# A change to a kernel

A Trainium2 kernel in raw Bass. Each change is traced through the code before it is run; then its result is given, and at the end why.

## The inputs

From the reference program:

~~~python
D_MODEL = 1024
BATCH = 1
SEQ = 256
DEPTH = 2
N_EVEN = (DEPTH + 1) // 2
N_ODD = DEPTH // 2
DIFF_HEADS = 4
DIFF_QK_DIM = 64
DIFF_V_DIM = 2 * DIFF_QK_DIM
ATTN_Q_BLOCK = 128
MOBA_HEADS = 4
MOBA_HEAD_DIM = 128
MOBA_BLOCK = 256
MOBA_TOPK = 3
MOBA_Q_CHUNK = 64
DIFF_QK_W = DIFF_HEADS * 2 * DIFF_QK_DIM
DIFF_V_W = DIFF_HEADS * DIFF_V_DIM
MOBA_W = MOBA_HEADS * MOBA_HEAD_DIM
HY_IN_W = 2 * DIFF_QK_W + DIFF_V_W + 3 * MOBA_W
HY_MIX_W = DIFF_V_W + MOBA_W
GLA_HEADS = 4
GLA_K_W = D_MODEL // 2
GLA_V_W = D_MODEL
GLA_DK = GLA_K_W // GLA_HEADS
GLA_DV = GLA_V_W // GLA_HEADS
GLA_GATE_RANK = 16
GLA_GATE_NORM = 16.0
GLA_CHUNK = 64
GLA_IN_W = 2 * GLA_K_W + 2 * GLA_V_W + GLA_GATE_RANK
D_FF = 4 * D_MODEL
ROPE_THETA = 10000.0
LN_EPS = 1e-5
RMS_EPS = 1e-5
DEEPNORM_ALPHA = (2 * DEPTH) ** 0.25
DEEPNORM_BETA = (8 * DEPTH) ** -0.25
N_MIXERS = 2
N_ATTN_LAYERS = (DEPTH + 1) // 2
N_POOL_LAYERS = DEPTH // 2
GRID_W = 64
EPS = 1e-6
HEAD_DIM = 64
N_KV_HEADS = 4
def setup_inputs(seed=0):
    out = dict(first_inputs(seed))
    for name, value in second_inputs(seed + 1).items():
        if name != "x":
            out[name + "_2"] = value
    return out
def setup_inputs(seed=0):
    import zlib
    import numpy as np
    out = dict(_drawn_inputs(seed))
    spreads = {}
    factors = {'diff_subln': 8.0,
     'gla_b_gate': 8.0,
     'gla_norm': 8.0,
     'attn_norm_2': 3.687,
     'attn_q_gain_2': 8.0,
     'attn_k_gain_2': 7.687,
     'xattn_norm_2': 7.551,
     'mem_norm_2': 5.282,
     'ffn_conv_b_2': 2.941}
    for name, (base, spread) in spreads.items():
        noise = np.random.default_rng([zlib.crc32(name.encode()), seed]).standard_normal(out[name].shape)
        drawn = base * np.exp(spread * noise) if base else spread * noise
        out[name] = jnp.asarray(drawn.astype(out[name].dtype))
    for name, factor in factors.items():
        out[name] = (out[name] * factor).astype(out[name].dtype)
    return out
~~~

## The kernel

This version passes the check below. Parts that the changes do not touch are left out, as marked.

~~~python
from contextlib import ExitStack
import numpy as np
import concourse.bass as bass
from concourse import mybir
from concourse.alu_op_type import AluOpType as ALU
ACT = mybir.ActivationFunctionType
AX = mybir.AxisListType.X
F32 = mybir.dt.float32
F32R = mybir.dt.float32r
BF16 = mybir.dt.bfloat16
U8 = mybir.dt.uint8
P = 128
D = 1024
T = 256
TT = T // P
# ... lines 16 to 30 left out
CH = 512
# ... lines 32 to 38 left out
C_IDENT = 0
# ... lines 40 to 45 left out
A_NAT = 0
# ... lines 47 to 50 left out
QK_SQ, QK_TMP, QK_P, QK_PT = 3072, 4096, 3072, 4096
# ... lines 52 to 60 left out
        self.s0, self.f0, self.r0 = Stage.slabs, Stage.frees, Stage.readies
# ... lines 62 to 67 left out
def plan():
    Stage.slabs = Stage.frees = Stage.readies = 0
    st = {}
# ... lines 71 to 95 left out
    for name, stage in st.items():
        if name in PREPS:
            stage.prep = PREPS.index(name)
    return st, Stage.slabs
# ... lines 100 to 106 stand in the diff
            "xattn_w_o", "ffn_w_up", "ffn_w_down"]
QK_HEADS = [(16, 4), (0, 8), (8, 8)]
def xn_count(name, t=TT - 1):
    return 2 * XNS.index(name) + t + 1
def x_count(name, t=TT - 1):
    return 2 * XS.index(name) + t + 1
def norm_count(name, t=TT - 1):
    return 2 * NORMS.index(name) + t + 1
def at(i, step, k):
    return k if i is None else i * step + k
def build(nc, d):
    st, S = plan()
    out = d["out"]
    with ExitStack() as ctx:
        def sb(name, shape, dt=F32):
            return ctx.enter_context(nc.sbuf_tensor(name, shape, dt))
        def sem(name):
            return ctx.enter_context(nc.semaphore(name))
# ... lines 125 to 129 left out
        X = sb("X", [P, TT, D])
        xn = sb("xn", [P, TT, D])
# ... lines 132 to 153 left out
        mx = sb("mx", [P, TT, 24])
        nb = sb("nb", [P, TT, 24])
        rs = sb("rs", [P, TT, 24])
        rr = sb("rr", [P, TT, 24])
        qsc = sb("qsc", [P, TT, 2, 16])
        pall = ctx.enter_context(nc.psum_tensor("ps", [P, 8, CH], F32))
        ps = [pall[:, i, :] for i in range(8)]
        xh, xl = xhl[:, :, 0, :], xhl[:, :, 1, :]
        ident = con[:, C_IDENT:C_IDENT + P]
# ... lines 163 to 169 left out
        def ar(col, *dims):
            n = int(np.prod(dims))
            v = arena[:, col:col + n]
            if len(dims) == 2:
                v = v.rearrange("p (a b) -> p a b", b=dims[1])
            elif len(dims) == 3:
                v = v.rearrange("p (a b c) -> p a b c", b=dims[1], c=dims[2])
            return v
# ... lines 178 to 192 left out
        def bank2(b):
            return ps[b].rearrange("p (a t) -> p a t", t=T)
        def bank4(b):
            return ps[b].rearrange("p (a t) -> p a t", t=P)
# ... lines 197 to 203 stand in the diff
            return v.rearrange("p h (n a s) -> p (h n) a s", a=2, s=s)
        raw_loaded = [sem(f"raw_loaded{i}") for i in range(LOWS)]
        wh_ready = sem("wh_ready")
        wl_ready = sem("wl_ready")
        slab_used = sem("slab_used")
        bank_free = sem("bank_free")
        bank_ready = sem("bank_ready")
        tr_done = sem("tr_done")
        xh_done = sem("xh_done")
# ... lines 213 to 233 left out
        xn_ready = sem("xn_ready")
# ... lines 235 to 242 left out
        scores_ready = sem("scores_ready")
        nb_ready = sem("nb_ready")
        exp_done = sem("exp_done")
        moba_free = sem("moba_free")
        diff_w = sem("diff_w")
        pT_ready = sem("pT_ready")
# ... lines 249 to 255 stand in the diff
        hid_sq = sem("hid_sq")
        hid_hi = sem("hid_hi")
        hid_lo = sem("hid_lo")
# ... lines 259 to 282 left out
        fill_done = sem("fill_done")
# ... lines 284 to 293 left out
        HY_PAIRS = []
        for t in range(TT):
            HY_PAIRS += [("diff", t, h) for h in range(4)] + [("moba", t, j) for j in range(2)]
        QK_PAIRS = [("gqa", t, j) for t in range(TT) for j in range(4)]
        XA_PAIRS = [("x", t, j) for j in range(2) for t in range(TT)]
        Q_HY, Q_QK = 0, len(HY_PAIRS)
        Q_XA = [Q_QK + len(QK_PAIRS), Q_QK + len(QK_PAIRS) + len(XA_PAIRS)]
        SCALE = {"diff": 64 ** -0.5, "moba": 128 ** -0.5, "gqa": 64 ** -0.5, "x": 256 ** -0.5}
        HY_FILLS = [(None, 0), (None, 2), ("diff", 0), ("diff", 2)] + [(None, b) for b in (8, 10, 12, 14)]
        QK_FILLS = [(None, b) for b in (8, 10, 0, 2, 4, 6)]
        def cols(kind, j):
            return {"diff": 2 * j, "moba": 8 + 2 * j, "gqa": 4 * j, "x": 2 * j}[kind]
        def key_pairs(kind, j):
            if j < 2:
                return qk[:, 4 + 2 * j:6 + 2 * j, :]
# ... lines 309 to 316 stand in the diff
            return bank2(slot)[:, :, 0:w]
        def gqa_pT(q):
            return qk[:, 12:16, :].rearrange("p a b -> p (a b)") if q % 2 else con[:, C_ROPE_D:C_ALL]
        def out_bank(kind, t, j):
            if kind == "diff":
# ... lines 322 to 329 stand in the diff
        def pbuf(kind):
            return {"diff": (HY_P, HY_PT), "moba": (HY_P, HY_PT), "gqa": (QK_P, QK_PT), "x": (XA_P, XA_PT)}[kind]
        GAINS = ["mem_norm0", "ln_mix_g0", "ln_mix_b0", "ln_ffn_g0", "ln_ffn_b0", "ln_mix_g1", "ln_mix_b1", "ln_ffn_g1", "ln_ffn_b1",
# ... lines 333 to 335 left out
        def _(sp):
# ... lines 337 to 349 left out
            for t in range(TT):
                sp.wait_ge(xn_ready, xn_count("final", t))
                sp.dma_start(out[0, t * P:(t + 1) * P, :], xn[:, t, :]).then_inc(out_done, 16)
            sp.wait_ge(out_done, 16 * TT)
        @block.gpsimd
        def _(pool):
# ... lines 356 to 359 left out
            def small(dst, src):
                nc.gpsimd.dma_start(dst, src).then_inc(small_loaded, 16)
            order = [0]
            def step(ins):
                order[0] += 1
                ins.then_inc(pool_order, 1)
                pool.wait_ge(pool_order, order[0])
            def norm(name, nh, scale, eps, ln=False, col=0):
                for t in range(TT):
                    pool.wait_ge(var_ready, norm_count(name, t))
                    dst = rmem[:, t:t + 1] if name == "mem" else rstd[:, t, col:col + nh]
                    src = mv[:, t, 1:2] if ln else var[:, t, col:col + nh]
# ... lines 372 to 389 left out
            for l in range(2):
                for a in range(4):
                    src = d["ffn_conv_w"][l, a] if a < 3 else d["ffn_conv_b"][l]
# ... lines 393 to 468 left out
        def _(act):
            order = [0]
            def step(ins):
                order[0] += 1
                ins.then_inc(act_order, 1)
                act.wait_ge(act_order, order[0])
# ... lines 475 to 481 left out
            def prep(name, base=0, ts=range(TT)):
                for t in ts:
                    for half in range(2):
                        act.wait_ge(tr_done, 4 * PREPS.index(name) + 2 * t + half + 1)
                        nc.scalar.activation(xh[:, 4 * half:4 * half + 4, t * P:(t + 1) * P], bank4(tr_bank(t, half, base, name)), ACT.Copy)\
                            .then_inc(xh_done, 1)
# ... lines 488 to 502 left out
            def rms_stats(src, w, v, ts=range(TT), junk=xn):
                for t in ts:
                    act.wait_ge(w, v(t))
                    nc.scalar.activation(junk[:, t, :], src[:, t, :], ACT.Square, accum_out=var[:, t, 0:1]).then_inc(var_ready, 1)
            def mem_prep(l):
                for t in range(TT):
                    for half in range(2):
                        act.wait_ge(mem_T, 4 * l + 2 * t + half + 1)
                        nc.scalar.activation(mT[:, 4 * half:4 * half + 4, 0, t * P:(t + 1) * P], bank4(4 + t + 2 * half), ACT.Copy).then_inc(mem_hi, 1)
            def fill_out(gap, k=0):
                i = FILL_GAPS.index(gap) + k
                l, kind, j = FILLS[i]
                act.wait_ge(slab_used, st["fill" + gap].s0 + k + 1)
                if i and i < 4:
                    act.wait_ge(kv_stored, 16 * i)
                dst = ar(XA_V, TT, D)[:, :, j * T:(j + 1) * T] if kind == "v" else xk[:, 2:4, :] if (l, j) == (1, 1) else kv_out
                nc.scalar.activation(dst, bank2(FILL_BANK[i]), ACT.Copy).then_inc(fill_done, 1)
                if i < 4:
                    act.wait_ge(fill_done, i + 1)
                    nc.scalar.dma_start(kv[i], kv_out.rearrange("p a t -> p (a t)")).then_inc(kv_stored, 16)
# ... lines 523 to 542 left out
            def softmax(pairs, q0, beside=None, before=None):
                def copy_pT(q):
                    kind, t, j = pairs[q - q0]
                    if kind != "diff":
                        return
                    w = width(kind, t)
                    act.wait_ge(pT_ready, q + 1)
                    if q >= 2:
                        act.wait_ge(pv_done, q - 1)
                    nc.scalar.activation(ar(HY_PT, 2, CH)[:, q % 2, 0:w], ps[ring(kind) + q % 2][:, 0:w], ACT.Copy).then_inc(wT_copied, 1)
                for q, (kind, t, j) in enumerate(pairs, q0):
                    w = width(kind, t)
                    pa, pt = pbuf(kind)
                    c = cols(kind, j)
# ... lines 557 to 568 stand in the diff
                    if q > q0:
                        copy_pT(q - 1)
                    if beside:
                        beside(q - q0)
            def ffn(name, base):
# ... lines 574 to 576 left out
                def group(g, i=None):
                    up = s0 + 2 * g - 1 if g else s0
                    act.wait_ge(slab_used, at(i, TURN, up + 1))
                    nc.scalar.activation(r[:, g % 2].rearrange("p (a t) -> p a t", t=T), halves(2 * (g % 2))[1], ACT.Copy).then_inc(up_low, 1)
                    act.wait_ge(hid_sq, at(i, TURN // 2, base + g + 1))
                    nc.scalar.activation(hh[:, g % 2, :, :].rearrange("p k t -> p (k t)"), h[:, g % 2, :], ACT.Copy).then_inc(hid_hi, 1)
# ... lines 583 to 597 left out
            def conv(name, l, base, cbase):
# ... lines 599 to 602 left out
                def mid(part, dst, ft, e, i):
                    act.wait_ge(bank_free, at(i, 8, stage.f0 + 4 + e + 1))
                    for a in range(2):
                        f = at(i, 8, ft + a)
                        ins = nc.scalar.activation(dst[:, a, :], u[:, part, a, :], ACT.Identity,
                                                   scale=cw[:, l, 1, bass.ds(f, 1)], bias=cw[:, l, 3, bass.ds(f, 1)])
                    ins.then_inc(conv_mid, 1)
                def group(g, i=None):
                    up = s0 + 3 * g - 1 if g else s0
                    act.wait_ge(slab_used, at(i, 12, up + 1))
                    if g:
                        act.wait_ge(conv_tap, at(i, 16, 2 * (cbase + 2 * g - 1)))
                    nc.scalar.activation(u[:, 0], halves(0)[1], ACT.Copy).then_inc(up_low, 1)
                    mid(0, cg[:, g % 2], 2 * g, 2 * g, i)
                    split(up + LOOKAHEAD, i, 12)
                    act.wait_ge(conv_tap, at(i, 16, 2 * (cbase + 2 * g + 1)))
                    nc.scalar.activation(sg[:, g % 2, :], cg[:, g % 2].rearrange("p a t -> p (a t)"), ACT.Silu).then_inc(gate_act, 1)
                    act.wait_ge(slab_used, at(i, 12, up + 2))
                    if g:
                        act.wait_ge(conv_tap, at(i, 16, 2 * (cbase + 2 * g)))
                    nc.scalar.activation(u[:, 1], halves(2)[1], ACT.Copy).then_inc(up_low, 1)
# ... lines 624 to 651 left out
            nat = ar(A_NAT, TT, 3072)
            def copy_nat(c):
                copy_a(g, (c, 2 * c), lambda t: nat[:, t, c * CH:(c + 1) * CH],
                       scale={0: SCALE["diff"], 2: SCALE["moba"]}.get(c, 1.0))
# ... lines 656 to 724 left out
            for t in range(TT):
# ... lines 726 to 728 left out
                if t == 0:
                    act.wait_ge(lv_ready, 17)
                    nc.scalar.activation(ar(GL_A01, 4, P), bank4(4), ACT.Copy).then_inc(a01_done, 1)
# ... lines 732 to 771 left out
            nat = ar(A_NAT, TT, 1536)
            for c, (h0, nh) in enumerate(QK_HEADS):
                splits(g, 2 * c, 2 * c + 2)
                copy_a(g, (c, 2 * c), lambda t: nat[:, t, QKV_COLS[c]:QKV_COLS[c] + CH], base=4)
                for t in range(TT):
                    e = 2 * c + t
                    act.wait_ge(bank_free, g.f0 + 4 + e + 1)
                    if e >= 2:
                        act.wait_ge(var_ready, norm_count("qk_k", 0) + e - 2)
                    nc.scalar.activation(ar(QK_SQ, 2, CH)[:, e % 2, 0:64 * nh], nat[:, t, 64 * h0:64 * (h0 + nh)], ACT.Square).then_inc(sq_done, 1)
                if c == 1:
                    blocks(8, QK_FILLS, 0, (0,))
            blocks(8, QK_FILLS, 0, (2,))
# ... lines 785 to 792 stand in the diff
            mem_prep(1)
            splits(st["wo"], 1, 2)
            rms_stats(X, x_ready, x_at("wo"), (0,))
            splits(st["wo"], 2, 3)
            rms_stats(X, x_ready, x_at("wo"), (1,))
            for l in range(2):
# ... lines 799 to 806 left out
                def exps_x(k):
                    _, t, j = XA_PAIRS[k]
                    q = Q_XA[l] + k
                    act.wait_ge(nb_ready, q + 1)
                    if k >= 2:
                        act.wait_ge(pT_ready, q - 1)
                    for u in range(2):
                        h = 2 * j + u
                        ins = nc.scalar.activation(ar(XA_P, 2, 2, T)[:, q % 2, u, :], bank2(k % 2)[:, u, :], ACT.Exp,
                                                   bias=nb[:, t, h:h + 1], accum_out=rs[:, t, h:h + 1])
                    ins.then_inc(exp_done, 1)
# ... lines 818 to 863 left out
        def _(dve):
            order = [0]
            def step(ins):
                order[0] += 1
                ins.then_inc(dve_order, 1)
            def sync():
                dve.wait_ge(dve_order, order[0])
# ... lines 871 to 879 left out
            def prep(name, base=0, ts=range(TT)):
                for t in ts:
                    for half in range(2):
                        dve.wait_ge(xh_done, 4 * PREPS.index(name) + 2 * t + half + 1)
                        part = slice(4 * half, 4 * half + 4), slice(t * P, (t + 1) * P)
                        nc.vector.tensor_tensor(xl[:, part[0], part[1]], bank4(tr_bank(t, half, base, name)), xh[:, part[0], part[1]].bitcast(F32),
                                                ALU.subtract).then_inc(bank_free, 1)
# ... lines 887 to 903 left out
            def mem_prep(l):
                for t in range(TT):
                    for half in range(2):
                        dve.wait_ge(mem_hi, 4 * l + 2 * t + half + 1)
                        part = slice(4 * half, 4 * half + 4), slice(t * P, (t + 1) * P)
                        nc.vector.tensor_tensor(mT[:, part[0], 1, part[1]], bank4(4 + t + 2 * half), mT[:, part[0], 0, part[1]].bitcast(F32),
                                                ALU.subtract).then_inc(mem_lo, 1)
# ... lines 911 to 937 left out
            def ln_ffn(l, f):
                w = wait_ffn(st[f"ffn{l}"].s0 + 2 * SQ_GROUPS, f)
                gg, bb = gain(f"ln_ffn_g{l}"), gain(f"ln_ffn_b{l}")
                for t in range(TT):
                    for c in range(2):
                        cs = slice(c * CH, (c + 1) * CH)
                        w(c, t)
                        step(nc.vector.scalar_tensor_tensor(X[:, t, cs], X[:, t, cs], ALPHA, ps[4 + 2 * c + t][:, :], ALU.mult, ALU.add,
                                                            accum_out=lnsum[:, t, c:c + 1]))
# ... lines 947 to 986 left out
            def rms_apply(name, gain_name, src=X, dst=xn, done=xn_ready, ts=range(TT)):
                gg = gain(gain_name)
                for t in ts:
                    dve.wait_ge(rstd_ready, norm_count(name, t))
                    nc.vector.scalar_tensor_tensor(dst[:, t, :], src[:, t, :], rstd[:, t, 0:1], gg, ALU.mult, ALU.mult).then_inc(done, 1)
# ... lines 992 to 1004 left out
            def softmax(pairs, q0, after, first=None):
                def post(q):
                    kind, t, j = pairs[q - q0]
                    w = width(kind, t)
                    if kind == "diff":
                        c = cols(kind, j)
                        p = ar(pbuf(kind)[0], 2, 2, T)[:, q % 2]
                        dve.wait_ge(exp_done, q + 1)
                        step(nc.vector.reciprocal(rr[:, t, c + 1:c + 2], rs[:, t, c + 1:c + 2]))
                        sync()
                        step(nc.vector.scalar_tensor_tensor(rr[:, t, c:c + 1], rs[:, t, c:c + 1], rr[:, t, c + 1:c + 2], lam[:, 2:3],
                                                            ALU.mult, ALU.mult))
                        sync()
                        nc.vector.scalar_tensor_tensor(p[:, 0, 0:w], p[:, 1, 0:w], rr[:, t, c:c + 1], p[:, 0, 0:w],
                                                       ALU.mult, ALU.add).then_inc(diff_w, 1)
                    else:
# ... lines 1021 to 1044 stand in the diff
                        post(q - 1)
                    if q >= q0 + 3:
                        after(q - q0 - 3)
                post(q0 + len(pairs) - 1)
                for k in range(len(pairs) - 3, len(pairs)):
                    after(k)
            def heads_out(dst, src, col, n, w, t):
                return nc.vector.tensor_tensor(dst.rearrange("p (h w) -> p h w", w=w), src.rearrange("p (h w) -> p h w", w=w),
                                               rr[:, t, col:col + n].unsqueeze(2).to_broadcast([P, n, w]), ALU.mult)
# ... lines 1054 to 1064 left out
            def ffn(name, base, lbase):
# ... lines 1066 to 1068 left out
                def group(g, i=None):
                    r2 = r[:, g % 2].rearrange("p (a t) -> p a t", t=T)
                    dve.wait_ge(up_low, at(i, TURN // 2, lbase + g + 1))
                    nc.vector.tensor_tensor(r2, halves(2 * (g % 2))[0], r2, ALU.add).then_inc(bank_free, 1)
                    dve.wait_ge(bank_free, at(i, TURN // 2, stage.f0 + 4 + g + 1))
                    nc.vector.scalar_tensor_tensor(h[:, g % 2, :], r[:, g % 2, :], 0.0, r[:, g % 2, :], ALU.max, ALU.mult).then_inc(hid_sq, 1)
                    dve.wait_ge(hid_hi, at(i, TURN // 2, base + g + 1))
# ... lines 1076 to 1092 left out
            def conv(name, l, base, cbase, lbase):
# ... lines 1094 to 1097 left out
                def sums(part, e, i):
                    dve.wait_ge(up_low, at(i, 8, lbase + e + 1))
# ... lines 1100 to 1149 left out
            nat = ar(A_NAT, TT, 3072)
# ... lines 1151 to 1206 left out
                step(nc.vector.tensor_tensor(dst, bank4(out_bank("diff", t, 0)), rstd[:, t, 0:4].unsqueeze(2).to_broadcast([P, 4, P]), ALU.mult))
# ... lines 1208 to 1305 left out
            nat = ar(A_NAT, TT, 1536)
            def head_sums(c, t):
                h0, nh = QK_HEADS[c]
                dve.wait_ge(sq_done, 2 * TT + 2 * c + t + 1)
                nc.vector.tensor_reduce(var[:, t, h0:h0 + nh], ar(QK_SQ, 2, CH)[:, t, 0:64 * nh].rearrange("p (h w) -> p h w", w=64),
                                        AX, ALU.add).then_inc(var_ready, 1)
# ... lines 1312 to 1342 left out
            for c in (1, 2):
# ... lines 1344 to 1347 left out
                for t in range(TT):
                    dve.wait_ge(bank_free, g.f0 + 4 + 2 * c + t + 1)
# ... lines 1350 to 1357 left out
            def query_scales(name, h0):
                for t in range(TT):
                    dve.wait_ge(rstd_ready, norm_count(name, t))
                    for a, scale in enumerate((SCALE["gqa"], -SCALE["gqa"])):
                        step(nc.vector.tensor_scalar(qsc[:, t, a, h0:h0 + 8], rstd[:, t, h0:h0 + 8], scale, None, ALU.mult))
                sync()
            def after_first():
                blocks(8, QK_FILLS, 4, (5,))
# ... lines 1366 to 1381 stand in the diff
            residual_rms(st["wo"], "xattn0", "xattn_norm0")
            for l in range(2):
                if l == 0:
                    prep("xq0")
                    splits(st["wo"], 3, 4)
# ... lines 1387 to 1389 left out
                def most_x(k):
                    _, t, j = XA_PAIRS[k]
                    dve.wait_ge(scores_ready, Q_XA[l] + k + 1)
                    nc.vector.tensor_reduce(nb[:, t, 2 * j:2 * j + 2], bank2(k % 2), AX, ALU.max, negate=True).then_inc(nb_ready, 1)
                def copy_x(k):
# ... lines 1395 to 1405 stand in the diff
                    if j == 1:
                        ins.then_inc(xn_ready, 1)
                for j in range(3):
# ... lines 1409 to 1431 left out
                else:
                    w = wait_a(st["xo1"])
# ... lines 1434 to 1472 left out
        def _(pe):
            def slab(s, i=None, step=0):
                pe.wait_ge(wl_ready, at(i, step, s + 1))
            def prep(src, w, v, base=0, warm=0, ts=range(TT), pairs=None):
                for t in ts:
                    if t and warm:
                        stay_warm(warm, 4)
                    pe.wait_ge(w, v(t))
                    for half in range(2):
                        for k in range(4):
                            c = (4 * half + k) * P
                            ins = nc.tensor.transpose(ps[tr_bank(t, half, base, pairs)][:, k * P:(k + 1) * P], src[:, t, c:c + P], ident)
                        ins.then_inc(tr_done, 1)
# ... lines 1486 to 1488 left out
            def chunk_a(stage, c, j, free=None, base=0, between=None, x=(xh, xl)):
                for half in range(2):
# ... lines 1491 to 1496 left out
                    for t, ks in ((0, (0, 1)), (1, (0, 1)), (0, (2, 3)), (1, (2, 3))) if s < 2 else [(t, range(4)) for t in range(TT)]:
                        if s < 2 and (t, ks[0]) == (0, 2):
                            slab(s)
                        if half == 0:
                            pe.wait_ge(bank_free, (stage.f0 if free is None else free) + 2 * c + t + 1)
                        if free is None and c == 0:
                            pe.wait_ge(bank_free, stage.f0 + (4 if half else 2 * t + 1))
# ... lines 1504 to 1509 left out
                            ins = nc.tensor.matmul(o, x[1][:, kt, ts], wa[:, k, :], start=False, stop=(kt == KT - 1))
                        if half == 1 and t == 0 and 3 in ks:
                            ins.then_inc(bank_ready, 1)
# ... lines 1513 to 1529 stand in the diff
                                pe.wait_ge(bank_free, stage.f0 + 2 * t + half + 1)
                            wa, wb = pair(s, CH)
                            o = ps[2 * c + t][:, :]
                            for k in range(4):
                                kt = 4 * half + k
                                nc.tensor.matmul(o, xh[:, kt, ts], wa[:, k, :], start=(kt == 0), stop=False)
                                nc.tensor.matmul(o, xh[:, kt, ts], wb[:, k, :], start=False, stop=False)
                                ins = nc.tensor.matmul(o, xl[:, kt, ts], wa[:, k, :], start=False, stop=(kt == KT - 1))
                            if t == 1:
                                ins.then_inc(slab_used, 1)
                        if t == 0:
                            ins.then_inc(bank_ready, 1)
            def mem_prep(l):
                pe.wait_ge(mem_normed, 2 * l + 2)
                for t in range(TT):
                    for half in range(2):
                        for k in range(4):
                            c = (4 * half + k) * P
                            ins = nc.tensor.transpose(ps[4 + t + 2 * half][:, k * P:(k + 1) * P], mem[l][:, t, c:c + P], ident)
                        ins.then_inc(mem_T, 1)
# ... lines 1550 to 1761 left out
            def scores(q, bank, kind, t, j):
                w = width(kind, t)
                if kind == "x":
                    pe.wait_ge(bank_free, st[f"xq{int(q >= Q_XA[1])}"].f0 + 4 + 2 * (j + 1))
                ts = slice(t * P, (t + 1) * P)
                both = score_bank(kind, bank, w)
                if kind in ("diff", "moba"):
                    nc.tensor.matmul(bank2(bank)[:, :, ts], identbf, maskbf.unsqueeze(1).to_broadcast([P, 2, P]), start=True, stop=False, skip_group_check=True)
                if kind == "diff":
                    ins = nc.tensor.matmul(both, qk[:, j, ts], key_pairs(kind, j)[:, :, 0:w], start=False, stop=True, skip_group_check=True)
                elif kind == "gqa":
                    for a in range(2):
                        for u in range(2):
                            hs = slice(64 * u, 64 * u + 64)
                            ins = nc.tensor.matmul(both[:, a, u, :], qk[hs, 2 * j + a, ts], qk[hs, 8 + j, :], start=True, stop=True)
                else:
                    for u in range(2):
                        o = bank2(bank)[:, u, 0:w]
                        if kind == "moba":
                            ins = nc.tensor.matmul(o, qk[:, 8 + 2 * j + u, ts], qk[:, 12 + 2 * j + u, 0:w], start=False, stop=True, skip_group_check=True)
                        else:
                            for k in range(2):
                                b = 2 * (2 * j + u) + k
                                kb = kv_out[:, b, :] if q >= Q_XA[1] and b < 2 else xk[:, b, :]
                                ins = nc.tensor.matmul(o, qk[:, b, ts], kb, start=(k == 0), stop=(k == 1))
                ins.then_inc(scores_ready, 1)
            ndiff = [0]
            copied = [0, 0]
            def probs_T(q, kind, t, j):
                w = width(kind, t)
                p = ar(pbuf(kind)[0], 2, 2, T)[:, q % 2]
                if kind == "diff":
                    ndiff[0] += 1
# ... lines 1795 to 1813 stand in the diff
                if kind == "moba" and t:
# ... lines 1815 to 1842 stand in the diff
                for k, pair in enumerate(pairs):
                    a = k + n - 1
                    if a < len(pairs):
# ... lines 1846 to 1856 stand in the diff
                return lambda t: x_count(name, t)
            def xn_at(name):
                return lambda t: xn_count(name, t)
# ... lines 1860 to 1875 left out
            nat = ar(A_NAT, TT, 3072)
# ... lines 1877 to 1880 left out
            def first_scores(half):
                if half == 0:
                    hy_blocks(range(4, 8))
                    pe.wait_ge(bank_free, st["hy_in"].f0 + 4 + 10)
# ... lines 1885 to 1888 left out
            pe.wait_ge(bank_free, st["hy_in"].f0 + 4 + 12)
# ... lines 1890 to 1902 left out
            pe.wait_ge(bank_free, g.f0 + 5)
            pe.wait_ge(fill_done, 2)
            for t in range(TT):
                nc.tensor.matmul(ps[4 + t][:, :], hlow[:, t * P:(t + 1) * P], wup, start=True, stop=True).then_inc(z_ready, 1)
            slab_wide(g.s0 + 2, 2)
            pe.wait_ge(bank_free, g.f0 + 6)
# ... lines 1909 to 1938 left out
            pe.wait_ge(bank_free, g.f0 + 8)
# ... lines 1940 to 1944 left out
            pe.wait_ge(bank_free, g.f0 + 4 + 5 + 8)
# ... lines 1946 to 1964 left out
            nat = ar(A_NAT, TT, 1536)
# ... lines 1966 to 1968 left out
            for c in range(3):
                if c == 2:
                    qk_blocks(range(2))
                pe.wait_ge(fill_done, 5 + min(c, 1))
                chunk_a(st["qkv"], c, 2 * c, base=4)
            pe.wait_ge(bank_free, st["qkv"].f0 + 4 + 4)
            fill("F")
            qk_blocks(range(2, 4))
            def first_quad():
                pe.wait_ge(blk_act, 4 + 2)
                pe.wait_ge(blk_dve, 4 + 1)
                scores(Q_QK, 0, *QK_PAIRS[0])
# ... lines 1981 to 1988 stand in the diff
                    fill("G", mid=lambda: prep(xn, xn_ready, xn_at("xattn0"), ts=(0,)))
                    prep(xn, xn_ready, xn_at("xattn0"), ts=(1,))
                def scores_x(k):
                    scores(Q_XA[l] + k, k % 2, *XA_PAIRS[k])
                def probs_x(k):
                    probs_T(Q_XA[l] + k, *XA_PAIRS[k])
# ... lines 1995 to 1998 left out
                if l == 0:
                    pe.wait_ge(kv_loaded, 16)
                    pe.wait_ge(fill_done, 9)
# ... lines 2002 to 2015 left out
                values_x(3, lambda: prep(xn, xn_ready, xn_at(f"x_heads{l}"), ts=(0,)))
                if l == 0:
                    project_out(st["xo0"], xn, xn_ready, xn_at("x_heads0"), first=False)
# ... lines 2019 to 2026 stand in the diff
                        keys(st["kv1"].s0 + j, j)
                    M = ar(PO_M, TT, 4 * T)
                    pe.wait_ge(pool_loaded, 32)
                    for t in range(TT):
                        pe.wait_ge(xn_ready, xn_count("pool", t))
# ... lines 2032 to 2039 left out
                    pe.wait_ge(bank_free, st["kv1"].f0 + 2)
# ... lines 2041 to 2052 left out
                    for c in range(2):
                        chunk_a(st["kv1"], c, 2 + 2 * c, free=st["kv1"].f0 - 2, base=4, x=(mT[:, :, 0, :], mT[:, :, 1, :]),
                                between=queries_T if c else None)
# ... lines 2056 to 2089 left out
def slabs(a):
    def cols(w, n0):
        return [w[:, n0:n0 + T].reshape(KT, P, T)]
    def chunk(w, n0):
        return [w[k:k + 4 * P, n0:n0 + CH].reshape(4, P, CH) for k in (0, 4 * P)]
# ... lines 2095 to 2106 left out
    def fills(gap):
        got = []
        for i, g in enumerate(FILL_GAPS):
            if g == gap:
# ... lines 2111 to 2116 stand in the diff
    for c in range(2):
        out += chunk(a["hy_w_out"], c * CH)
    out += fills("A")
# ... lines 2120 to 2127 left out
    for c in range(2):
        out += chunk(a["gla_w_out"], c * CH)
    out += fills("D")
    out += ffn(a["ffn_w1"][1], a["ffn_w2"][1])
    out += fills("E")
    for c in range(3):
# ... lines 2134 to 2140 stand in the diff
            for j in range(2, 4):
                out += cols(a["xattn_w_kv"][l], j * T)
            for c in range(2):
                out += chunk(a["xattn_w_kv"][l], D + c * CH)
# ... lines 2145 to 2166 left out
        for kind in ("mix", "ffn"):
# ... lines 2168 to 2183 left out
~~~

## The check

Each version is built for the chip and then run in the instruction-level simulator with its race detector on. The run must end, and the outputs must be finite and agree with the reference within bounds. A version can fail by a data race, a semaphore race, a deadlock, NaN or inf, wrong values, a read of memory that it has not written, or a refusal by the build. The simulator fills memory that was never written with NaN and refuses most reads of bytes that still belong to an earlier tile.

## Change 1, to the kernel above

~~~diff
--- before.py
+++ after.py
@@ -100,7 +100,7 @@
 NORMS = ["mem", "hy_heads", "ln_mix0", "ln_ffn0", "gla_heads", "ln_mix1", "ln_ffn1", "attn", "qk_k", "qk_q0", "qk_q1",
          "xattn0", "ffn0", "pool", "xattn1", "ffn1", "final"]
 PREPS = ["hy_in", "hy_out", "ffn0", "gla", "gla_out", "ffn1", "qkv", "wo", "xq0", "xo0", "conv0", "xq1", "xo1", "conv1"]
-XNS = ["hy_heads", "gla_heads", "attn", "qk_heads", "xattn0", "x_heads0", "ffn0", "pool", "xattn1", "x_heads1", "ffn1", "final"]
+XNS = ["hy_heads", "gla_heads", "attn", "xattn0", "x_heads0", "ffn0", "pool", "xattn1", "x_heads1", "ffn1", "final"]
 XS = ["mix0", "ffn0", "mix1", "ffn1", "wo", "xo0", "conv0", "pool", "xo1", "conv1"]
 QKV_COLS = [D, 0, CH]
 STREAMED = ["hy_w_in", "hy_w_out", "ffn_w1", "ffn_w2", "gla_w_in", "gla_w_out", "xattn_w_kv", "attn_w_qkv", "attn_w_o", "xattn_w_q",
@@ -197,7 +197,9 @@
         def halves(b):
             return [pall[:, b:b + 2, k * T:(k + 1) * T] for k in range(2)]
         def tr_bank(t, half, base=0, pairs=None):
-            return half if pairs in ("wo", "hy_out") and t == 0 else base + t + 2 * half
+            if pairs == "wo":
+                return 6 + half
+            return half if pairs == "hy_out" and t == 0 else base + t + 2 * half
         def pair(s, n):
             return [v.rearrange("p (k n) -> p k n", n=n) for v in (wh[:, s % RING, :], wl[:, s % LOWS, :])]
         def two(v, s):
@@ -249,7 +251,8 @@
         pT_copied = sem("pT_copied")
         wT_copied = sem("wT_copied")
         pv_done = sem("pv_done")
-        half_out = sem("half_out")
+        p_norm = sem("p_norm")
+        q_copied = sem("q_copied")
         sq_done = sem("sq_done")
         up_low = sem("up_low")
         q_low = sem("q_low")
@@ -309,8 +312,6 @@
             return xn[:, 1, :].rearrange("p (b t) -> p b t", t=T)[:, 2 * (j - 2):2 * (j - 2) + 2, :]
         def ring(kind):
             return 2 if kind in ("x", "gqa") else 3
-        def heads(kind):
-            return 4 if kind == "gqa" else 2
         def score_bank(kind, slot, w):
             if kind == "gqa":
                 return pall[:, 2 * slot:2 * slot + 2, :].rearrange("p u (j s) -> p j u s", s=T)
@@ -322,8 +323,6 @@
                 return 5 if t == 0 else 7
             if kind == "moba":
                 return 6
-            if kind == "gqa":
-                return 6 + j // 2
             return 4 + 2 * t + j
         def width(kind, t):
             return P * (t + 1) if kind in ("diff", "moba") else T
@@ -557,12 +556,10 @@
                     act.wait_ge(nb_ready, q + 1)
                     if q >= 2:
                         act.wait_ge(pT_ready, q - 1)
-                    for u in range(heads(kind)):
+                    for u in range(2):
                         sc = score_bank(kind, (q - q0) % ring(kind), w)
-                        ins = nc.scalar.activation(ar(pa, 2, heads(kind), T)[:, q % 2, u, 0:w], sc[:, u // 2, u % 2, :] if kind == "gqa" else sc[:, u, :], ACT.Exp,
-                                                   bias=nb[:, t, c + u:c + u + 1],
-                                                   scale=qsc[:, t, 0, c + u:c + u + 1] if kind == "gqa" else 1.0,
-                                                   accum_out=rs[:, t, c + u:c + u + 1])
+                        ins = nc.scalar.activation(ar(pa, 2, 2, T)[:, q % 2, u, 0:w], sc[:, u, :], ACT.Exp,
+                                                   bias=nb[:, t, c + u:c + u + 1], accum_out=rs[:, t, c + u:c + u + 1])
                     ins.then_inc(exp_done, 1)
                     if before:
                         before(q - q0)
@@ -785,8 +782,32 @@
             fill_out("F")
             splits(st["fillF"], 0, 1)
             blocks(8, QK_FILLS, 4, (4,))
-            softmax(QK_PAIRS, Q_QK, None, lambda k: fill_out("F", 1) if k == 0 else None)
-            prep("wo", ts=(0,))
+            def exps_q(k):
+                _, t, j = QK_PAIRS[k]
+                q = Q_QK + k
+                act.wait_ge(nb_ready, q + 1)
+                if k >= 2:
+                    act.wait_ge(pT_ready, q - 1)
+                sc = score_bank("gqa", k % 2, T)
+                for u in range(4):
+                    h = 4 * j + u
+                    ins = nc.scalar.activation(ar(QK_P, 2, 4, T)[:, k % 2, u, :], sc[:, u // 2, u % 2, :], ACT.Exp, bias=nb[:, t, h:h + 1],
+                                               scale=qsc[:, t, 0, h:h + 1], accum_out=rs[:, t, h:h + 1])
+                ins.then_inc(exp_done, 1)
+            def copy_q(k):
+                act.wait_ge(pT_ready, Q_QK + k + 1)
+                if k >= 2:
+                    act.wait_ge(tr_done, 4 * PREPS.index("wo") + k // 2)
+                nc.scalar.activation(gqa_pT(k), pall[:, 4:6, :].rearrange("p b s -> p (b s)"), ACT.Copy).then_inc(q_copied, 1)
+            for k in range(len(QK_PAIRS)):
+                exps_q(k)
+                if k == 0:
+                    fill_out("F", 1)
+                else:
+                    copy_q(k - 1)
+                if k == 4:
+                    prep("wo", ts=(0,))
+            copy_q(len(QK_PAIRS) - 1)
             splits(st["fillF"], 1, 2)
             splits(st["wo"], 0, 1)
             prep("wo", ts=(1,))
@@ -1021,24 +1042,13 @@
                         dve.wait_ge(pT_ready, q + 1)
                         if q >= 2:
                             dve.wait_ge(pv_done, q - 1)
-                        if kind == "gqa":
-                            ins = nc.vector.tensor_copy(gqa_pT(q), pall[:, 4:6, :].rearrange("p b s -> p (b s)"))
-                        else:
-                            ins = nc.vector.tensor_copy(ar(pbuf(kind)[1], 2, CH)[:, q % 2, 0:2 * w], ps[ring(kind) + q % 2][:, 0:2 * w])
-                        ins.then_inc(pT_copied, 1)
+                        nc.vector.tensor_copy(ar(pbuf(kind)[1], 2, CH)[:, q % 2, 0:2 * w], ps[ring(kind) + q % 2][:, 0:2 * w]).then_inc(pT_copied, 1)
                 for q, (kind, t, j) in enumerate(pairs, q0):
                     w = width(kind, t)
                     c = cols(kind, j)
                     dve.wait_ge(scores_ready, q + 1)
                     sc = score_bank(kind, (q - q0) % ring(kind), w)
-                    if kind == "gqa":
-                        most = mx[:, t, c:c + 4]
-                        step(nc.vector.tensor_reduce(most.rearrange("p (j u) -> p j u", u=2), sc, AX, ALU.max))
-                        sync()
-                        ins = nc.vector.tensor_tensor(nb[:, t, c:c + 4], most, qsc[:, t, 1, c:c + 4], ALU.mult)
-                    else:
-                        ins = nc.vector.tensor_reduce(nb[:, t, c:c + 2], sc, AX, ALU.max, negate=True)
-                    ins.then_inc(nb_ready, 1)
+                    nc.vector.tensor_reduce(nb[:, t, c:c + 2], sc, AX, ALU.max, negate=True).then_inc(nb_ready, 1)
                     if first and q == q0:
                         first()
                     if q > q0:
@@ -1366,16 +1376,31 @@
                 query_scales("qk_q1", 8)
             query_scales("qk_q0", 0)
             splits(st["fillF"], 0, 1)
-            def qk_heads(t, c):
-                dve.wait_ge(pv_done, Q_QK + 4 * t + 2 * c + 2)
-                step(nc.vector.reciprocal(rr[:, t, 8 * c:8 * c + 8], rs[:, t, 8 * c:8 * c + 8]))
+            def most_q(k):
+                _, t, j = QK_PAIRS[k]
+                dve.wait_ge(scores_ready, Q_QK + k + 1)
+                most = mx[:, t, 4 * j:4 * j + 4]
+                step(nc.vector.tensor_reduce(most.rearrange("p (j u) -> p j u", u=2), score_bank("gqa", k % 2, T), AX, ALU.max))
                 sync()
-                heads_out(xn[:, t, c * CH:(c + 1) * CH], ps[out_bank("gqa", t, 2 * c)][:, :], 8 * c, 8, 64, t).then_inc(xn_ready if c else half_out, 1)
-            softmax(QK_PAIRS, Q_QK, lambda k: qk_heads(k // 4, k % 4 // 2) if k in (1, 3, 5) else None, after_first)
-            prep("wo", ts=(0,))
+                nc.vector.tensor_tensor(nb[:, t, 4 * j:4 * j + 4], most, qsc[:, t, 1, 4 * j:4 * j + 4], ALU.mult).then_inc(nb_ready, 1)
+            def norm_q(k):
+                _, t, j = QK_PAIRS[k]
+                p = ar(QK_P, 2, 4, T)[:, k % 2]
+                dve.wait_ge(exp_done, Q_QK + k + 1)
+                step(nc.vector.reciprocal(rr[:, t, 4 * j:4 * j + 4], rs[:, t, 4 * j:4 * j + 4]))
+                sync()
+                nc.vector.tensor_tensor(p, p, rr[:, t, 4 * j:4 * j + 4].unsqueeze(2).to_broadcast([P, 4, T]), ALU.mult).then_inc(p_norm, 1)
+            for k in range(len(QK_PAIRS)):
+                most_q(k)
+                if k == 0:
+                    after_first()
+                else:
+                    norm_q(k - 1)
+                if k == 5:
+                    prep("wo", ts=(0,))
+            norm_q(len(QK_PAIRS) - 1)
             splits(st["fillF"], 1, 2)
             splits(st["wo"], 0, 1)
-            qk_heads(1, 1)
             mem_apply(1)
             prep("wo", ts=(1,))
             mem_prep(1)
@@ -1395,11 +1420,11 @@
                     q = Q_XA[l] + k
                     dve.wait_ge(pT_ready, q + 1)
                     if k >= 2:
-                        dve.wait_ge(pv_done, q - 1)
+                        dve.wait_ge(pv_done, q - 1 - len(QK_PAIRS))
                     nc.vector.tensor_copy(ar(XA_PT, 2, CH)[:, q % 2, :], ps[2 + q % 2][:, :]).then_inc(pT_copied, 1)
                 def xa_after(t, j):
                     k = XA_PAIRS.index(("x", t, j))
-                    dve.wait_ge(pv_done, Q_XA[l] + k + 1)
+                    dve.wait_ge(pv_done, Q_XA[l] + k + 1 - len(QK_PAIRS))
                     step(nc.vector.reciprocal(rr[:, t, 2 * j:2 * j + 2], rs[:, t, 2 * j:2 * j + 2]))
                     sync()
                     ins = heads_out(xn[:, t, j * CH:(j + 1) * CH], ps[4 + 2 * t + j][:, :], 2 * j, 2, T, t)
@@ -1513,17 +1538,17 @@
                     ins.then_inc(slab_used, 1)
                     if between:
                         between(half)
-            def project_out(stage, src, w, v, between=None, first=True, at_c=0):
+            def project_out(stage, src, w, v, between=None, first=True):
                 if first:
                     prep(src, w, v, ts=(0,))
                 for t in range(TT):
                     ts = slice(t * P, (t + 1) * P)
                     for c in range(2):
                         for half in range(2):
-                            if (t, c, half) == (0, 1, 1):
+                            if src is not None and (t, c, half) == (0, 1, 1):
                                 prep(src, w, v, ts=(1,))
-                            if between and (t, c, half) == (1, at_c, 1):
-                                between()
+                            if between:
+                                between((t, c, half))
                             s = stage.s0 + 2 * c + half
                             slab(s)
                             if c == 0:
@@ -1795,19 +1820,15 @@
                     pe.wait_ge(diff_w, ndiff[0])
                 else:
                     pe.wait_ge(exp_done, q + 1)
-                if kind == "gqa":
-                    p = ar(QK_P, 2, 4, T)[:, q % 2]
-                    if q > Q_QK:
-                        pe.wait_ge(pT_copied, len(HY_PAIRS) - 8 + q - Q_QK)
-                for u in range(1 if kind == "diff" else heads(kind)):
+                for u in range(1 if kind == "diff" else 2):
                     for k in range(w // P):
                         c = u * w + k * P
-                        o = ps[4 + c // CH][:, c % CH:c % CH + P] if kind == "gqa" else ps[ring(kind) + q % 2][:, c:c + P]
+                        o = ps[ring(kind) + q % 2][:, c:c + P]
                         ins = nc.tensor.transpose(o, p[:, u, k * P:(k + 1) * P], ident)
                 ins.then_inc(pT_ready, 1)
             def values(q, kind, t, j, v, mid=None):
                 w = width(kind, t)
-                pT = gqa_pT(q) if kind == "gqa" else ar(pbuf(kind)[1], 2, CH)[:, q % 2]
+                pT = ar(pbuf(kind)[1], 2, CH)[:, q % 2]
                 copied[kind == "diff"] += 1
                 pe.wait_ge(wT_copied if kind == "diff" else pT_copied, copied[kind == "diff"])
                 n = w // P
@@ -1815,28 +1836,44 @@
                     pe.wait_ge(moba_free, 1)
                 if kind == "x" and j == 0:
                     pe.wait_ge(bank_free, st[f"xq{int(q >= Q_XA[1])}"].f0 + 4 + 3 + t)
-                if kind == "gqa" and t and j == 0:
-                    pe.wait_ge(half_out, 1)
-                if kind == "gqa" and t and j == 2:
-                    pe.wait_ge(xn_ready, xn_count("qk_heads", 0))
                 bank = ps[out_bank(kind, t, j)]
-                for u in range(1 if kind == "diff" else heads(kind)):
-                    h = j if kind == "diff" else heads(kind) * j + u
+                for u in range(1 if kind == "diff" else 2):
+                    h = j if kind == "diff" else 2 * j + u
                     if mid and u == 1:
                         mid()
                     if kind == "diff":
                         o, vc, vw = bank[:, j * P:(j + 1) * P], 2048 + j * P, P
                     elif kind == "moba":
                         o, vc, vw = bank[:, h * P:(h + 1) * P], 2560 + h * P, P
-                    elif kind == "gqa":
-                        o, vc, vw = bank[:, (h % 8) * 64:(h % 8 + 1) * 64], 1280 + (h // 4) * 64, 64
                     else:
                         o, vc, vw = bank[:, u * T:(u + 1) * T], h * T, T
                     for k in range(n):
                         c = u * w + k * P
                         ins = nc.tensor.matmul(o, pT[:, c:c + P], v[:, k, vc:vc + vw], start=(k == 0), stop=(k == n - 1))
                 ins.then_inc(pv_done, 1)
-            def attention(pairs, q0, v, started=0, before_last=None, in_last=None, first_values=None):
+            def probs_q(k):
+                pe.wait_ge(p_norm, k + 1)
+                if k:
+                    pe.wait_ge(q_copied, k)
+                p = ar(QK_P, 2, 4, T)[:, k % 2]
+                for u in range(4):
+                    for b in range(TT):
+                        c = u * T + b * P
+                        ins = nc.tensor.transpose(ps[4 + c // CH][:, c % CH:c % CH + P], p[:, u, b * P:(b + 1) * P], ident)
+                ins.then_inc(pT_ready, 1)
+            def values_q(k, v):
+                _, t, j = QK_PAIRS[k]
+                pe.wait_ge(q_copied, k + 2)
+                if t:
+                    pe.wait_ge(bank_free, st["wo"].f0 + 1 + j // 2)
+                for b in range(TT):
+                    for a in range(2):
+                        pT = gqa_pT(k + a).rearrange("p (u b s) -> p u b s", b=TT, s=P)[:, :, b, :]
+                        o = ps[6 + j // 2][64 * a:64 * a + 64, :].rearrange("p (u s) -> p u s", s=P)
+                        vc = 1280 + (j + a) * 64
+                        ins = nc.tensor.matmul(o, v[:, b, vc:vc + 64], pT, start=(b == 0), stop=(b == TT - 1))
+                ins.then_inc(tr_done, 1)
+            def attention(pairs, q0, v, started=0, before_last=None, in_last=None):
                 n = ring(pairs[0][0])
                 for k in range(started, n - 1):
                     scores(q0 + k, k, *pairs[k])
@@ -1846,11 +1883,8 @@
                         scores(q0 + a, a % n, *pairs[a])
                     if before_last and k == len(pairs) - 1:
                         before_last()
-                    if k == 1 and first_values:
-                        first_values()
-                        values(q0, *pairs[0], v)
                     probs_T(q0 + k, *pair)
-                    if k > (1 if first_values else 0):
+                    if k:
                         values(q0 + k - 1, *pairs[k - 1], v)
                 values(q0 + len(pairs) - 1, *pairs[-1], v, in_last)
             def x_at(name):
@@ -1981,8 +2015,34 @@
                 qk_blocks(range(4, 6), bank=4)
             fill("F", 1, mid=first_quad)
             blocks_done(8, QK_FILLS)
-            attention(QK_PAIRS, Q_QK, nat, started=1, first_values=lambda: pe.wait_ge(fill_done, 8), before_last=lambda: prep(xn, xn_ready, xn_at("qk_heads"), ts=(0,), pairs="wo"))
-            project_out(st["wo"], xn, xn_ready, xn_at("qk_heads"), lambda: mem_prep(1), first=False)
+            def scores_q(k):
+                scores(Q_QK + k, k % 2, *QK_PAIRS[k])
+            scores_q(1)
+            probs_q(0)
+            scores_q(2)
+            probs_q(1)
+            scores_q(3)
+            pe.wait_ge(fill_done, 8)
+            values_q(0, nat)
+            probs_q(2)
+            scores_q(4)
+            probs_q(3)
+            scores_q(5)
+            values_q(2, nat)
+            probs_q(4)
+            scores_q(6)
+            probs_q(5)
+            scores_q(7)
+            values_q(4, nat)
+            probs_q(6)
+            def last_pairs(at):
+                if at == (0, 0, 1):
+                    probs_q(7)
+                if at == (0, 1, 0):
+                    values_q(6, nat)
+                if at == (1, 0, 1):
+                    mem_prep(1)
+            project_out(st["wo"], None, None, None, last_pairs, first=False)
             for l in range(2):
                 g = st[f"xq{l}"]
                 if l == 0:
@@ -2019,8 +2079,8 @@
                     fill("H", mid=lambda: prep(xn, xn_ready, xn_at("ffn0"), ts=(0,)))
                     prep(xn, xn_ready, xn_at("ffn0"), ts=(1,))
                 else:
-                    project_out(st["xo1"], xn, xn_ready, xn_at("x_heads1"), first=False, at_c=1,
-                                between=lambda: prep(xn, xn_ready, xn_at("ffn1"), base=4, ts=(0,)))
+                    project_out(st["xo1"], xn, xn_ready, xn_at("x_heads1"), first=False,
+                                between=lambda at: prep(xn, xn_ready, xn_at("ffn1"), base=4, ts=(0,)) if at == (1, 1, 1) else None)
                 conv(f"conv{l}", 2 * SQ_GROUPS + CV_GROUPS * l)
                 if l == 0:
                     for j in range(2):
@@ -2111,6 +2171,7 @@
                 l, kind, j = FILLS[i]
                 got += cols(a["xattn_w_kv"][l], (D if kind == "v" else 0) + j * T)
         return got
+    paired = a["attn_w_o"].reshape(2, 2, 4, 64, D).transpose(0, 2, 1, 3, 4).reshape(D, D)
     out = []
     for n0 in (0, 512, 1536, 2048, 1024, 2560):
         out += chunk(a["hy_w_in"], n0)
@@ -2134,7 +2195,7 @@
         out += chunk(a["attn_w_qkv"], QKV_COLS[c])
     out += fills("F")
     for c in range(2):
-        out += chunk(a["attn_w_o"], c * CH)
+        out += chunk(paired, c * CH)
     out += fills("G")
     for l in range(2):
         if l:
~~~

### Trace

1. Hunks in order.
- `XNS` drops "qk_heads": later `xn_count` values fall by 2.
- `tr_bank`: "wo" maps to bank `6 + half` for both t.
- `half_out` removed; `p_norm`, `q_copied` added. `heads` and the gqa `out_bank` removed.
- ACT `softmax` loses gqa; new `exps_q`, `copy_q` (banks 4-5 into `gqa_pT`), with `prep("wo", ts=(0,))` at k == 4.
- DVE `softmax` loses gqa; new `most_q`, `norm_q` (in place on `QK_P`), with `prep("wo", ts=(0,))` at k == 5; `qk_heads` removed.
- `copy_x`, `xa_after`: `pv_done` targets lowered by 8.
- PE: `project_out` calls `between` at every (t, c, half); `probs_T`, `values` lose gqa; new `probs_q`, `values_q` (banks 6, 7, increments `tr_done`); a hand-written PE order.
- Host: rows of `attn_w_o` permuted into `paired`.

2. Counts. `Q_QK` = 12, `Q_XA[0]` = 20. `PREPS.index("wo")` = 7, so `tr_done` stands at 28 before the stage. `values_q(0, 2, 4, 6)` raise it to 29..32, the four increments the two removed PE `prep` calls gave; "xq0" still starts at 32. `scores_ready`, `nb_ready`, `exp_done`, `pT_ready` still get 8 each. `pv_done` loses 8: the first cross pair makes 13, and `xa_after` with k = 0 waits 20 + 1 - 8 = 13. `pT_copied` loses 8 increments and PE's `copied[0]` loses 8 calls. `xn_ready` loses 2, as `XNS` does. Other `pv_done` waits in the cross attention, if any, are left out.

3. Is there a cycle around ACT's early `prep`? ACT order: exps 0, fill_out, exps 1, copy 0, exps 2, copy 1, exps 3, copy 2, exps 4, copy 3, prep(t 0), exps 5. The prep waits `tr_done` 29 and 30. 30 comes from `values_q(2)`, which waits `q_copied` 4, given by copy 3 just before. PE before it runs `probs_q(3)` (`p_norm` 4, from `norm_q(3)`, after `most_q(4)`, after `scores_q(4)`, issued earlier) and `scores_q(5)`. Nothing needs exps 5, so it proceeds. DVE's prep at k == 5 follows `norm_q(4)` (exps 4, done) and waits `xh_done` 29, 30 from that ACT prep. `values_q(4)` waits `q_copied` 6 and `bank_free` f0 + 1; copy 5 needs `probs_q(5)`, issued before it. `values_q(6)` waits `q_copied` 8; copy 7 needs `probs_q(7)`, issued at (0, 0, 1), and `tr_done` 28 + 3 = 31 from `values_q(4)`. `probs_q(7)` precedes `slab(s0 + 1)`, and needs `norm_q(7)`, which DVE runs before its splits. Every wait can be met on the printed lines.

4. Score banks 0-3. `scores_q(k + 2)` overwrites slot k % 2, read by `most_q(k)` and `exps_q(k)`. It follows `probs_q(k)`, which waits `p_norm` k + 1, behind `exp_done`, behind `nb_ready`. That holds for k = 0 (`probs_q(0)`, `scores_q(2)`) through k = 5 (`probs_q(5)`, `scores_q(7)`). `project_out` writes bank 0 at (0, 0, 0) after `probs_q(6)`, so slot 0 is read out. Bank 2 (slot 1, pair 7) is written at (0, 1, 0), after `probs_q(7)` waited `p_norm` 8.

5. `QK_P`. `exps_q(k)` rewrites half k % 2 after `pT_ready` q - 1, which counts `probs_q(k - 2)`: k = 2, q = 14, wait 13, made by `probs_q(0)`. `norm_q(k - 2)` precedes that transpose. In `norm_q` the reciprocal is followed by `sync()` before `rr` is read.

6. Banks 4-5. `probs_q(k)` waits `q_copied` k, so copy k - 1 has finished. `probs_q(0)` has no such wait; the old `probs_T` for q = `Q_QK` had none either, and stood behind `blocks_done(8, QK_FILLS)`, which is kept; its body is left out. `mem_prep(1)` writes banks 4-7 at (1, 0, 1): `values_q(6)` waited `q_copied` 8, and the c == 0 waits on `bank_free` f0 + 3 and f0 + 4 cover banks 6 and 7. At (1, 0, 1), though, `between` runs before the wait for f0 + 4; only f0 + 3 (bank 6) has been waited when `mem_prep(1)` is issued.

7. Following that gap. `mem_prep(1)` writes `ps[4 + t + 2 * half]`: banks 4, 6, 5, 7. Bank 7 holds `values_q(6)`, read by ACT (`xh_done` 32) and DVE (`bank_free` f0 + 4). What does PE know? Its first line is `pe.wait_ge(mem_normed, 2 * l + 2)` = 4. On DVE, `mem_apply(1)` stands before `prep("wo", ts=(1,))`, so if it is the source of `mem_normed`, it says nothing of the prep's reads. f0 + 3 implies `xh_done` 31 and `tr_done` 31 only: bank 6 read by both engines. `slab(s)` waits on `wl_ready` for slabs up to s0 + 3, made at (0, 1, 1). ACT runs `splits(st["wo"], 0, 1)`, then `prep("wo", ts=(1,))`, `mem_prep(1)`, and later `splits(st["wo"], 1, 2)`; ACT's `mem_prep(1)` waits `mem_T` from the PE call in question, so those later splits cannot gate slabs s0..s0 + 3. They are look-ahead splits, and give no order over bank 7.

8. Was the old code exposed? With the old `tr_bank`, t = 1 of "wo" used `0 + 1 + 2 * half` = banks 1 and 3, so `mem_prep(1)` touched none of them; the same call position was safe. Now t = 1, half 1 lives in bank 7. The PE transposes into `ps[7]` are unordered with ACT's Copy and DVE's subtract from `bank4(7)`. The DVE read of half 1 comes directly after the increment f0 + 3 and must still wait for ACT, while PE has 12 matmuls and 12 transposes before bank 7. The Trainium skill, "PSUM — Partial Sum Buffer", states that two engines on one bank and quadrant collide, with wrong reads. No printed wait closes this.

9. `gqa_pT`. Copy k overwrites the buffer read by the `values_q` holding k - 2. k = 2, 3 wait `tr_done` 29; k = 4, 5 wait 30; k = 6, 7 wait 31. Each matches. The odd buffer `qk[:, 12:16]` is disjoint from blocks 0-9 read by `scores`. The dtype of `qk` and `con` is left out, so the ACT Copy's legality into them rests on unseen lines.

10. `values_q` matmuls. a = 0 writes partitions 0-63, a = 1 writes 64-127, each 4 x 128 = 512 columns. The two groups interleave in one bank, but the same page says groups in different quadrants are independent, and `start` clears only the quadrants written. Bank 6 or 7 as fill "F" 1 is freed by `fill_done` 8; t = 1 reuse waits f0 + 1 (j = 0) and f0 + 2 (j = 2).

11. `paired`. Bank half c, block u, partition 64a + d is head 4(2c + a) + u. The reshape indexes (c, a, u, d) and transposes to (c, u, a, d), so row block 4c + u, partition 64a + d holds that head's weights. The values agree.

12. Weighing. Counts, deadlock and values close. How interleaved groups without `skip_group_check` and the 3-D moving operand are checked is unknown, and an objection to them would come first, but nothing printed shows a refusal. The missing order between `mem_prep(1)`'s writes to bank 7 and the two reads of `prep("wo", ts=(1,))` half 1 exists on every schedule. The forecast is a data race on bank 7.

Verdict before the run: it fails with a data race (chance of passing: 14 in 100).

### Result

The version failed with a data race.

~~~text
PsumBankConflict: PSUM bank conflict (core 0): PE WRITE(ps) and the earlier Activation READ(ps) both use PSUM bank 7, partitions 0-31, and nothing orders them: the earlier instruction is Activation instruction #387 and engine PE is only synchronized with Activation instructions through #386.
Prior Instruction I-1572 : ACT Activation wait:S[tr_done]>=32 out=[dt.float32r@xhl_set+2176:[[4096, 128], [512, 4], [1, 128]]] in=[dt.float32@ps_set+3584:[[4096, 128], [1, 512]], 0, 1, 0] func=ActivationFunctionType.Copy  update:S[xh_done]++1
Current Instruction I-8527 :  PE Matmult out=[dt.float32@ps_set+3584:[[4096, 128], [1, 128]]] in=[dt.float32@con_set:[[1408, 128], [1, 128]], dt.float32@arena_set+7168:[[9728, 128], [1, 128]]] start_tensor_calc=True stop_tensor_calc=True is_transpose=True tile_size=(128, 128) tile_position=(0, 0) 
~~~

## Trying a fix

Steps 6 to 8 found it: ACT's Copy waiting `tr_done` 32 is `prep("wo", ts=(1,))`, half 1; the PE transpose into bank 7 is `mem_prep(1)`. PE must wait for `st["wo"].f0 + 4` first; waiting inside `last_pairs` preserves the instruction order.

~~~diff
--- before.py
+++ after.py
@@ -2042,4 +2042,5 @@
                     values_q(6, nat)
                 if at == (1, 0, 1):
+                    pe.wait_ge(bank_free, st["wo"].f0 + 4)
                     mem_prep(1)
             project_out(st["wo"], None, None, None, last_pairs, first=False)
~~~

The fourth `bank_free` increment follows DVE's read of bank 7, which waits for ACT's Copy, so both readers precede PE's transpose. Both engines reach those reads before their own `mem_prep(1)`, so no cycle arises, and project_out takes the same wait moments later. No count changes. The remaining risk is a later fault, such as a left-out `pv_done` wait whose target was not lowered by eight. Chance of passing: 80 in 100.

The patched version passed the check.

The run confirms the added order on bank 7 in the simulator; the patched version was not run on a chip. It cures the fault and keeps the whole change. The hook's transposes into banks 4, 6 and 5 now stand behind the wait as well, an overlap given up. A later hook position, such as (1, 1, 0), would also stand after the wait for f0 + 4; it was not tried. The left-out `pv_done` waits that the forecast feared stopped nothing.

## Why change 1 failed

The Trainium skill, "PSUM — Partial Sum Buffer", gives the rule: accesses by two engines to one bank and quadrant need a semaphore between them. Before the change, t = 1 of "wo" used banks 1 and 3, which `mem_prep(1)` never writes, so the hook needed no wait for that stage's reads. On a chip (not run) an overlap would collide, or overwrite attention output before it is read.

The trace in hindsight. Step 7 decided it, on the gap opened in step 6, and step 8 holds on why the earlier kernel was safe. Step 6's "the c == 0 waits on `bank_free` f0 + 3 and f0 + 4 cover banks 6 and 7" is false for bank 7, as that step's next sentence shows. Step 9's "blocks 0-9 read by `scores`" is also false: `qk[hs, 8 + j, :]` with j up to 3 reaches block 11, though `qk[:, 12:16]` is still disjoint from blocks 0-11. Step 3's "Every wait can be met on the printed lines" claims too much: PE meets `slab(s)` at (0, 0, 0), ahead of `probs_q(7)`, and no printed line increments the `wl_ready` that it waits on. The end of the patched run shows that the wait can be met. Step 7 leaned on left-out bodies (`splits`, `mem_apply`), and the message bears out that they give no order here. The patched version's pass settles, for the build and the simulator, the doubts of steps 9 and 12 (ACT's Copy into `gqa_pT`, interleaved groups, the 3-D moving operand), step 6's unseen `blocks_done` and step 2's unseen `pv_done` waits.

To carry over. When a change moves a stage to other PSUM banks, list every access by another engine to the same banks and quadrants, including calls made through hooks such as `between`. Check that a semaphore orders each of them against the stage's own accesses. The wait may stand ahead of the hook or inside it, as in the patch, but it must come before the access.
